# A change to a kernel

A Trainium2 kernel in raw Bass. Each change is traced through the code before it is run; then its result is given, and at the end why.

## The inputs

From the reference program:

~~~python
D_MODEL = 1024
BATCH = 1
SEQ = 512
DEPTH = 2
DEC_BATCH = 8
DEC_SEQ = 4
PAST_LEN = 1024
PAGE_SIZE = 128
N_AB_LAYERS = (DEPTH + 1) // 2
N_C_LAYERS = DEPTH // 2
N_HEADS_A = 8
HEAD_DIM_A = 64
ATTN_W = N_HEADS_A * HEAD_DIM_A
MOBA_BLOCK = 256
MOBA_TOPK = 3
Q_CHUNK = 32
CONV_CH = D_MODEL // 2
CONV_W = 3
IN_AB = 3 * ATTN_W + 3 * CONV_CH
CHUNK_C = 128
N_GROUPS_C = 8
C_WIDTH = D_MODEL
C_GROUP = C_WIDTH // N_GROUPS_C
D_FF = 4 * D_MODEL
EPS = 1e-6
kernel_name = "moba_shortconv_gmlp_hybrid_step"
_drawn_inputs = setup_inputs
def setup_inputs(seed: int = 0) -> dict:
    key = jax.random.key(seed)
    ks = jax.random.split(key, 24)
    n_pages = PAST_LEN // PAGE_SIZE
    n_used = DEC_BATCH * n_pages
    n_pool = n_used + n_used // 4
    page_table = jax.random.permutation(ks[0], n_pool)[:n_used].reshape(DEC_BATCH, n_pages).astype(jnp.int32)
    def nrm(k, shape, scale=1.0):
        return jax.random.normal(k, shape, jnp.float32) * scale
    return {
        "x_prompt": nrm(ks[1], (BATCH, SEQ, D_MODEL)),
        "x_sample": nrm(ks[2], (DEC_BATCH, DEC_SEQ, D_MODEL)),
        "cache_k": nrm(ks[3], (N_AB_LAYERS, n_pool, PAGE_SIZE, N_HEADS_A, HEAD_DIM_A)),
        "cache_v": nrm(ks[4], (N_AB_LAYERS, n_pool, PAGE_SIZE, N_HEADS_A, HEAD_DIM_A)),
        "state_conv": nrm(ks[5], (N_AB_LAYERS, DEC_BATCH, CONV_W - 1, CONV_CH)),
        "page_table": page_table,
        "c_prompt": nrm(ks[6], (BATCH, D_MODEL)),
        "c_sample": nrm(ks[7], (DEC_BATCH, D_MODEL)),
        "norm_g": 1.0 + nrm(ks[8], (DEPTH, 2, D_MODEL), 0.02),
        "w_ada": nrm(ks[9], (DEPTH, D_MODEL, 6 * D_MODEL), D_MODEL ** -0.5),
        "b_ada": nrm(ks[10], (DEPTH, 6 * D_MODEL), 0.02),
        "w_in_ab": nrm(ks[11], (N_AB_LAYERS, D_MODEL, IN_AB), D_MODEL ** -0.5),
        "conv_w": nrm(ks[12], (N_AB_LAYERS, CONV_W, CONV_CH), CONV_W ** -0.5),
        "w_out_ab": nrm(ks[13], (N_AB_LAYERS, ATTN_W + CONV_CH, D_MODEL), (ATTN_W + CONV_CH) ** -0.5),
        "w_in_c": nrm(ks[14], (N_C_LAYERS, D_MODEL, 2 * C_WIDTH), D_MODEL ** -0.5),
        "g_v": 1.0 + nrm(ks[15], (N_C_LAYERS, C_WIDTH), 0.02),
        "w_s": nrm(ks[16], (N_C_LAYERS, N_GROUPS_C, CHUNK_C, CHUNK_C), CHUNK_C ** -0.5),
        "b_s": 1.0 + nrm(ks[17], (N_C_LAYERS, N_GROUPS_C, CHUNK_C), 0.02),
        "w_out_c": nrm(ks[18], (N_C_LAYERS, C_WIDTH, D_MODEL), C_WIDTH ** -0.5),
        "w_ff1": nrm(ks[19], (DEPTH, D_MODEL, D_FF), D_MODEL ** -0.5),
        "w_ff2": nrm(ks[20], (DEPTH, D_FF, D_MODEL), D_FF ** -0.5),
        "g_final": 1.0 + nrm(ks[21], (D_MODEL,), 0.02),
    }
def setup_inputs(seed=0):
    import zlib
    import numpy as np
    out = dict(_drawn_inputs(seed))
    spreads = {}
    factors = {'g_v': 2.883, 'b_s': 7.503, 'g_final': 2.733}
    for name, (base, spread) in spreads.items():
        noise = np.random.default_rng([zlib.crc32(name.encode()), seed]).standard_normal(out[name].shape)
        drawn = base * np.exp(spread * noise) if base else spread * noise
        out[name] = __import__('jax').numpy.asarray(drawn.astype(out[name].dtype))
    for name, factor in factors.items():
        out[name] = (out[name] * factor).astype(out[name].dtype)
    return out
~~~

## The kernel

This version passes the check below. Parts that the changes do not touch are left out, as marked.

~~~python
import concourse.bass as bass
from concourse import mybir
from contextlib import ExitStack
import numpy as np
D = 1024
KC = D // 128
NH, HD = 8, 64
SEQ = 512
NB, NT = 8, 4
PAGE, NPAGES = 128, 8
PAST = PAGE * NPAGES
POOL_PAGES = 80
NTOK = SEQ + NB * NT
# ... lines 14 to 22 left out
def trunk_kernel(nc, a, out):
# ... lines 24 to 42 left out
    y_all = place("y_tok", [128, 5, D], at=H0)
# ... lines 44 to 59 left out
    gf_row = place("gf_row", [128, D], at=A0)
# ... lines 61 to 115 left out
    sq = place("sq", [128, 2, NTOK], at=S0)
# ... lines 117 to 163 left out
    with ctx:
        G = [ctx.enter_context(nc.psum_tensor(f"gemm{i}", [128, 1024], f32)) for i in range(2)]
        XA = ctx.enter_context(nc.psum_tensor("aux_ps", [128, 2, 512], f32))
        ST = ctx.enter_context(nc.psum_tensor("stat_ps", [128, 2, 512], f32))
# ... lines 168 to 176 left out
        ada0_in = [sem(f"ada0_in{k}") for k in range(KC)]
# ... lines 178 to 188 left out
        NORM_KEYS += [("mod", "sq", "acc", "st", "rs") + k for k in (APPLY + EARLY, EARLY, APPLY + EARLY)]
        norm = [{k: sem(f"norm{n}_{k}") for k in keys} for n, keys in enumerate(NORM_KEYS)]
        fin = {k: sem(f"fin_{k}") for k in ("zero", "g", "tp", "cp", "gm", "sq", "rs", "y", "ya")}
        out_done = sem("out_done")
        y_out = sem("y_out")
# ... lines 194 to 226 left out
        def per_row(rows):
            return rows.unsqueeze(2).broadcast_to([128, NB, NT])
        LAST = [(m, None) for m in range(6)] + [(6, 0), (7, 0), (6, 1), (7, 1)]
        TILES = {None: (0, 1, 2, 3, 4), 0: (0, 1), 1: (2, 3, 4)}
        def last_rows(slot, ps):
            return G[slot][:, 256:512] if ps == 0 else G[slot][:, 512:800]
# ... lines 233 to 235 left out
        VB = [XA[:, :, :], ST[:, :, :]]
# ... lines 237 to 266 left out
        ADA1_IN = [(ada0_in[0], 48), (ada0_in[1], 48), (ada0_in[2], 48), (ada0_in[3], 48), (ada_in[0], 16), (ada_in[1], 16),
                   (ada0_in[2], 64), (ada0_in[3], 64)]
        FAST = (1, 2, 3)
        SB0, SB5 = G[0][:, 512 - T0W:512], G[0][:, 512:512 + T0W]
        SB1 = [G[1][:, 512 - T0W:512], G[1][:, 512:512 + T0W]]
        ACT_FORM = [(act_b1, 0, 1), (act_t1, 0, 2), (act_t2, 0, 3), (act_b2, 0, 6), (act_t3, 0, 4), (act_b2, T0W, 6), (None, 0, 5)]
        PAIR_T = [T + 16 * b + 2 * j for T in (T_FF0, T_FF1) for b in FAST for j in range(4)]
        def fast_ix(layer, b):
            return 3 * layer + b - 1
        def w_quarter(buf, p, odd, m):
            return buf[:, p % 2, odd:KC:2, 128 * m:128 * m + 128]
        W_AT = {0: (0, 0), 1: (1, 0), 2: (1, 4), 3: (0, 4), 4: (2, 0), 5: (2, 4), 6: (3, 0)}
        def w_part(buf, k):
            slot, c0 = W_AT[k]
            return buf[:, slot, c0:c0 + 4, :]
        W_RAW = {"b1": (0, (0, 0)), "b21": (3, (1, 0)), "t4": (6, (1, 1))}
        W_SUMS = {"t12": (1, 2, 3), "t3b22": (4, 0, 4)}
        EARLY_FORMS = {"b1": 1, "t12": 2, "b21": 3}
        FIRST_FORMS = {"b1": 1, "b21": 2, "t12": 3}
        def early_form(n, name):
            return 3 * n + (EARLY_FORMS if n % 4 else FIRST_FORMS)[name]
        LATE_FORMS = {"t3b22": 1, "t4": 2}
        EVEN_FORMS, ODD_FORMS = {0: 0, 1: 1, 3: 2, 5: 3}, {1: 0, 2: 1, 4: 2, 6: 3}
        MIX = [0, 4, 5, 1, 6, 2, 7, 3]
        LO_AT = [4, 5, 6, 7, 0, 1, 2, 3]
        def mix_src(c):
            return ab[:, c, :] if c < 4 else ab[:, 8 + c, :]
        block = ctx.enter_context(nc.Block())
        @block.sync
        def _(sp):
            sp.dma_start(c_rows[0:1, :], a["c_prompt"]).then_inc(c_in, 16)
            sp.dma_start(c_rows[1:9, :], a["c_sample"]).then_inc(c_in, 16)
            sp.dma_start(ident[:, :], a["k_ident"]).then_inc(c_in, 16)
            for tt in range(4):
                sp.dma_start(x_tok[:, tt, :], a["x_prompt"][0, 128 * tt:128 * tt + 128, :]).then_inc(x_head if tt < 2 else x_in, 16)
            sp.dma_start(xs_tok[:, :], a["x_sample"].rearrange("b t n -> (b t) n")).then_inc(x_in, 16)
            sp.dma_start(vec_rows[0:96, :], a["b_ada"].rearrange("l (c n) -> (l c) n", n=128)).then_inc(vec_in, 16)
            sp.dma_start(vec_rows[96:128, :], a["norm_g"].rearrange("l s (c n) -> (l s c) n", n=128)).then_inc(vec_in, 16)
            sp.dma_start(vec_rows2[:, :], a["conv_w"].rearrange("l w (c n) -> (l w c) n", n=128)).then_inc(vec_in, 16)
            def load_panel(p, slot, src, wait=True):
                if wait:
                    sp.wait_ge(lo_done, 2 * p - 2)
                sp.dma_start(raw[:, slot, :, :], src).then_inc(raw_in[slot], 16)
            def two_panels(p, view, col, rows=None):
                for s in range(2):
# ... lines 312 to 317 stand in the diff
            load_panel(1, 1, panel["in_ab"][:, :, 256:512], wait=False)
            def load_consts():
                for dst, src in ((dist, "k_dist"), (head_mask, "k_head_mask"), (own_bias, "k_own_bias"), (slopes, "k_slopes"),
                                 (rank4, "k_rank4"), (k_row, "k_row"), (past_off, "k_past_off"),
                                 (slope_row, "k_slope_row"), (rep4, "k_rep4"), (blk_mask, "k_blk_mask"), (tri, "k_tri")):
                    sp.dma_start(dst[:, :], a[src]).then_inc(const_in, 16)
            AB_PANEL = [0, 256, 512, 768, 1024, 1280, 2048, 2304, 2560, 2816, 1536, 1792]
            def ab_panel(p):
                load_panel(p, p % 2, panel["in_ab"][:, :, AB_PANEL[p]:AB_PANEL[p] + 256])
            def k_index(g, quarter):
                m0 = 64 * g + 8 * quarter
                _, page = nc.values_load_multi_w_load_instructions(pages_ix[0:1, m0:m0 + 8], engines=(mybir.EngineType.SP,),
                                                                   min_val=0, max_val=POOL_PAGES - 1)
                return page
            def k_pages(g, quarter, page=None):
                pos = k_pos(g, 8 * quarter)
                page = k_index(g, quarter) if page is None else page
                for i in range(8):
                    sp.wait_ge(page_free, pos + i + 1)
                    sp.dma_start(kv_ring[:, (pos + i) % 8, :],
                                 a["cache_k"][0].rearrange("a p h d -> a p (h d)")[ds(page[i], 1), :, :]
                                 .rearrange("a p n -> (a p) n")).then_inc(pg_in[(pos + i) % 8], 16)
            ab_panel(2)
            sp.wait_ge(ix_in, 16)
            first_pages = k_index(0, 0)
            sp.wait_ge(norm[0]["h"], KC)
            ab_panel(3)
            k_pages(0, 0, first_pages)
            load_consts()
            ab_panel(4)
            k_pages(0, 1)
            k_pages(0, 2)
            ab_panel(5)
            k_pages(0, 3)
            ab_panel(6)
            k_pages(1, 0)
            k_pages(1, 1)
            ab_panel(7)
            k_pages(1, 2)
            k_pages(1, 3)
            ab_panel(8)
            ab_panel(9)
            ab_panel(10)
            ab_panel(11)
            two_panels(12, panel["out_ab"], 0)
            two_panels(14, panel["out_ab"], 512)
            def load_ff(layer, p0):
                for b in range(4):
                    with sp.Fori(0, 2) as i:
                        two_panels(p0 + 8 * b + 2 * i, ff1_v[layer], 1024 * b + 512 * i)
                    with sp.Fori(0, 2) as i:
                        two_panels(p0 + 8 * b + 4 + 2 * i, ff2_v[layer], 512 * i, rows=KC * b)
            load_ff(0, T_FF0 // 2)
            for part, col in ((0, D), (4, 0)):
                with sp.Fori(0, 2) as i:
                    two_panels(T_C // 2 + part + 2 * i, panel["in_c"], col + 512 * i)
# ... lines 374 to 381 stand in the diff
            sp.wait_ge(y_out, 80)
            sp.wait_ge(out_done, 16 * N_STORES)
        @block.gpsimd
        def _(pool):
            def load_parts(c, part):
                pool.wait_ge(ada_used, c - 1)
                pool.dma_start(ada_w[:, c % 2, :].rearrange("p (h n) -> p h n", h=2),
                               ada_half[:, c % 8, part:part + 3:2, :]).then_inc(ada_in[c % 2], 16)
            def load_ada(c, slot, src):
                pool.wait_ge(ada_used, c - 1)
                pool.dma_start(ada_w[:, slot, :], src).then_inc(ada_in[slot], 16)
            ada_half = a["w_ada"][0].rearrange("(k p) (h n) -> p k h n", p=128, n=1024)
            ada_v = [a["w_ada"][l].rearrange("(k p) (g n) -> g p k n", p=128, n=2048) for l in range(2)]
            def add_squares(s, m):
                pool.wait_ge(s["sq"], m + 1)
                if m > 1:
                    pool.wait_ge(s["acc"], m - 1)
                nc.gpsimd.tensor_tensor(ssq[:, :], ssq[:, :], sq[:, m % 2, :], ALU.add).then_inc(s["acc"], 1)
            def norm_apply(nn, chunks=range(KC)):
                s = norm[nn]
                base = SHIFT[nn]
                for c in chunks:
                    if nn == 0 and c == 0:
                        continue
                    if nn == 0 and c == 4:
                        pool.wait_ge(s["mod"], 2)
                    pool.wait_ge(s["u"], c + 1)
                    if nn == 0 and c >= 2:
                        pool.wait_ge(s["h"], c - 1)
                        pool.wait_ge(s["hi"], c - 1)
                    dst = hf[:, c % 2, SEQ:] if nn == 0 else h_all[:, c, SEQ:]
                    nc.gpsimd.tensor_tensor(bt(dst), bt(uu[:, c % 2, SEQ:]),
                                            per_row(amod[:, c, 1:9]), ALU.mult).then_inc(s["sm"], 1)
                    pool.wait_ge(s["sm"], 2 * c + 1)
                    nc.gpsimd.tensor_tensor(bt(dst), bt(dst),
                                            per_row(adaT[:, base + c, 1:9]), ALU.add).then_inc(s["sm"], 1)
            pool.wait_ge(x_head, 32)
            ada_col = a["w_ada"][0].rearrange("(k p) (s h n) -> p k s h n", p=128, h=2, n=512)
            for half in range(2):
                for k in range(KC):
                    pool.dma_start(ADA0[half][k].rearrange("p (s n) -> p s n", s=2),
                                   ada_col[:, k, 0:2, half, :]).then_inc(ada0_in[4 * half + k // 2], 16)
            def load_first(k):
# ... lines 425 to 541 left out
            pool.dma_start(gv_row[:, :], a["g_v"].broadcast_to([128, D])).then_inc(gm_in, 16)
            pool.dma_start(bs_row[:, :, :].rearrange("p g t -> p (g t)"),
                           a["b_s"].rearrange("l g t -> l (g t)").broadcast_to([128, D])).then_inc(gm_in, 16)
# ... lines 545 to 552 left out
            pool.dma_start(gf_row[:, :], a["g_final"].rearrange("(a n) -> a n", a=1).broadcast_to([128, D])).then_inc(fin["g"], 16)
        @block.scalar
        def _(act):
            A = nc.scalar.activation
            def split_hi(u):
# ... lines 558 to 561 left out
                A(w_hi[:, s, :, :], raw[:, (s // 2) % 2, :, 128 * (s % 2):128 * (s % 2) + 128], ACT.Copy).then_inc(hi_done, 1)
# ... lines 563 to 568 left out
            def copy_out(t, slot, dst, idx):
                act.wait_ge(unit_done, UD0 + t + 1)
                A(dst[:, ds(idx, 1), :], gall[slot].unsqueeze(1), ACT.Copy).then_inc(psum_free, 1)
            def relu_at(n, which):
                return 8 * (n // 12 + 1) + 2 * n + which
            def form_hi(n, name):
# ... lines 575 to 585 left out
                if name in W_RAW:
                    act.wait_ge(raw_in[p % 2], 16 * (p // 2 + 1))
                    A(w_part(w_hi, k), w_quarter(raw, p, *src), ACT.Copy).then_inc(done, 1)
                else:
                    act.wait_ge(ws_add, WS_ADD0 + 4 * n + W_SUMS[name][2])
                    A(w_hi[:, slot, :, :], w_sum[:, src:src + 2, :, :].rearrange("p a k n -> p (a k) n"), ACT.Copy).then_inc(done, 1)
            def forms_even_hi(layer, i):
# ... lines 593 to 595 left out
                A(act_b1[:, i, 0, :], h_all[:, 2 * i, 0:T0W], ACT.Copy).then_inc(act_hi, 1)
                act.wait_ge(t_add, T_ADD0 + 4 * Q + 1)
                A(act_t1[:, i, 0, :], t_sum[:, 0, :], ACT.Copy).then_inc(act_hi, 1)
            def forms_odd_hi(layer, i):
                Q, s = 4 * layer + i, norm[1 + 2 * layer]
                act.wait_ge(t_add, T_ADD0 + 4 * Q + 2)
                A(act_t2[:, i, 0, :], t_sum[:, 1, :], ACT.Copy, scale=-1.0).then_inc(act_hi, 1)
                act.wait_ge(t_add, T_ADD0 + 4 * Q + 3)
                A(act_t3[:, i, 0, :], t3_sum[:, i, 1, :], ACT.Copy).then_inc(act_hi, 1)
                act.wait_ge(t_add, T_ADD0 + 4 * Q + 4)
                A(act_t4[i][:, 0, :], t4_sum[i][:, 1, :], ACT.Copy).then_inc(act_hi, 1)
# ... lines 607 to 609 left out
                A(act_b2[:, i, 0, :], h_all[:, 2 * i + 1, :], ACT.Copy).then_inc(act_hi, 1)
            def fast_up(layer, b):
                B = fast_ix(layer, b)
                def seed(n, t):
                    act.wait_ge(prod, PROD0 + 5 * n + 1)
                    act.wait_ge(psum_free, t if n % 4 > 1 else PAIR_T[4 * B] + 2)
                    A(SB1[n % 2], SB0, ACT.Copy).then_inc(bank_cp, 1)
                def keep_p5(n):
                    act.wait_ge(prod, PROD0 + 5 * n + 2)
                    act.wait_ge(c22_sum, C22_SUM0 + n)
                    A(p_cp[:, 0, :], SB5, ACT.Copy).then_inc(bank_cp, 1)
                def keep_u2(n, t):
                    act.wait_ge(prod, PROD0 + 5 * n + 3)
                    act.wait_ge(psum_free, t + 1)
                    A(p_cp[:, 1, :], SB1[n % 2], ACT.Copy).then_inc(bank_cp, 1)
# ... lines 625 to 674 left out
            def ada_copy(g, dst=ada_sb):
                act.wait_ge(ada_used, 8 * g + 8)
                act.wait_ge(ada_tp, g)
                A(dst[:, :], AP[:, :], ACT.Copy).then_inc(ada_copied, 1)
            def square(s, m):
                if m == 0:
                    A(ssq[:, :], x[:, m, :], ACT.Square).then_inc(s["sq"], 1)
# ... lines 682 to 684 left out
                A(sq[:, m % 2, :], x[:, m, :], ACT.Square).then_inc(s["sq"], 1)
# ... lines 686 to 690 left out
            def y_hi(s, c):
                act.wait_ge(s["y"], 2 * c + 2)
                A(hn[:, c, 0, 0:NTOK], uu[:, c % 2, :], ACT.Copy).then_inc(s["yh"], 1)
            def shift_hi(nn, T, groups):
                act.wait_ge(ada_T, groups)
                act.wait_ge(unit_done, UD0 + T)
                A(hn[:, :, 0, NTOK:NTOK + NROW], adaT[:, SHIFT[nn]:SHIFT[nn] + KC, :], ACT.Copy)
                A(hn[:, :, 0, NTOK + NROW:NTOK + NROW + 1], adaT[:, SHIFT[nn]:SHIFT[nn] + KC, 0:1],
                  ACT.Copy).then_inc(norm[nn]["sh"], 1)
# ... lines 700 to 717 left out
            def early_relu(q, s, j, m, n, between=None):
# ... lines 719 to 726 left out
                A(hid[:, ds(m, 1), 0, :], rel[:, s % 2, :].unsqueeze(1), ACT.Square).then_inc(relu_hi, 1)
# ... lines 728 to 732 left out
            def apply_chunk(nn, c):
# ... lines 734 to 744 left out
                A(hn[:, c, 0, 0:NTOK], hf[:, c % 2, :], ACT.Copy).then_inc(s["hi"], 1)
# ... lines 746 to 749 left out
            A(c_tr[:, :, :], AP[:, 0:72].rearrange("p (k r) -> p k r", r=9), ACT.Copy).then_inc(act_c, 1)
# ... lines 751 to 763 left out
            A(rstd[:, 0:SEQ], ST[:, 0, :], ACT.Copy).then_inc(norm[0]["rs"], 1)
            A(rstd[:, SEQ:], ST[:, 1, 0:32], ACT.Copy).then_inc(norm[0]["rs"], 1)
            act.wait_ge(half_pe, 1)
            A(ada_sb[:, 0:256], AP[:, 0:256], ACT.Copy).then_inc(half_cp, 1)
# ... lines 768 to 772 left out
            A(ada_sb[:, 256:512], AP[:, 256:512], ACT.Copy).then_inc(ada_copied, 1)
# ... lines 774 to 786 left out
            def k_even(g, n):
# ... lines 788 to 791 left out
                A(kT[:, :, b, 128 * pg:128 * pg + 128], KTB[0].rearrange("p (r n) -> p r n", r=4), ACT.Copy).then_inc(kt_act, 1)
# ... lines 793 to 795 left out
            def p_copy(g, i):
                act.wait_ge(p_pe, 3 * g + i + 1)
                if i < 2:
                    A(pT[:, g, 4 * i:4 * i + 4, :], TP.rearrange("p (j n) -> p j n", j=4), ACT.Copy).then_inc(p_act, 1)
                else:
                    A(pT_own[:, g, :], TP[0:16, 0:128], ACT.Copy).then_inc(p_act, 1)
# ... lines 802 to 816 left out
            for i in range(4):
                act.wait_ge(tma_pe, i + 1)
                dst = v_own if i < 2 else k_own
                A(dst[:, i % 2, :], TP[0:16, :], ACT.Copy).then_inc(tma_ev, 1)
# ... lines 821 to 825 left out
            for t in range(13, 18):
                if t == 17:
                    act.wait_ge(cv_pe, 1)
                    A(st_T[:, :, :].rearrange("p c r -> p (c r)"), TP[:, 0:64], ACT.Copy).then_inc(cv_ev, 1)
# ... lines 830 to 833 left out
            for i in range(8):
                act.wait_ge(tmb_pe, i + 1)
                dst = k_tok if i < 4 else v_tok
                A(dst[:, i % 4, :], TMB[i], ACT.Copy).then_inc(tmb_ev, 1)
# ... lines 838 to 843 left out
            def mix(n0, n1):
                for c in MIX[n0:n1]:
# ... lines 846 to 849 left out
                    A(mix_hi_t[:, c, :], mix_src(c), ACT.Copy).then_inc(mix_hi, 1)
# ... lines 851 to 853 left out
            def turned(h):
                for n, j in enumerate((2, 0)):
                    act.wait_ge(a_tp, 4 * h + 3 + n)
                    if h >= 2:
                        act.wait_ge(a_o, h // 2)
                    if h == 1:
                        act.wait_ge(out_done, 16 * 12)
                    A(PT[h % 2][:, PTO[j]:PTO[j] + 512 - 128 * j], PTB[h % 2][j][:, 0:512 - 128 * j], ACT.Copy).then_inc(a_ev, 1)
            split_hi(ahead(4, 2))
            copy_out(18, 0, ab, idx_of(18))
            exps(0)
            split_hi(ahead(4, 3))
            exps(1)
            for p in range(NH // 2):
                turned(2 * p)
                turned(2 * p + 1)
                if p == 0:
                    copy_out(19, 0, ab, idx_of(19))
                    split_hi(ahead(5, 0))
                if p == 2:
                    mix(0, 2)
                if p in (1, 2):
                    copy_out(20 + p, 0, ab, idx_of(20 + p))
                if p == 2:
                    mix(2, 5)
                if p < 3:
                    exps(2 * p + 2)
                if p == 3:
                    mix(5, 7)
                act.wait_ge(a_o, p + 1)
                A(ab[:, p, 0:SEQ], OUTB, ACT.Copy).then_inc(a_out, 1)
                if p < 3:
                    exps(2 * p + 3)
                if p == 0:
                    copy_out(20, 0, ab, idx_of(20))
                elif p < 3:
                    split_hi(ahead(5, p))
                if p == 2:
                    copy_out(23, 0, ab, 15)
            mix(7, KC)
            split_hi(ahead(5, 3))
            act.wait_ge(cv_pe, 2)
            A(cv_out[:, :], TP[0:18, :], ACT.Copy).then_inc(cv_ev, 1)
            act.wait_ge(out_done, 16 * 12)
            resid_and_y(T_OUT, 1, 3)
            def token_chunk(n):
                c, ps = LAST[n]
# ... lines 901 to 910 stand in the diff
                    m = 128 if tt < 4 else 32
                    src = VB[n % 2][:, 0, 128 * tt:128 * tt + 128] if tt < 4 else VB[n % 2][0:32, 1, 0:128]
                    ins = A(fin_junk[0:m, tt, :], src, ACT.Square, scale=D ** -0.5, accum_out=fin_ss[0:m, c, tt:tt + 1])
                ins.then_inc(fin["sq"], 1)
            def last_rstd(ps):
                t0, t1 = TILES[ps][0], TILES[ps][-1] + 1
                act.wait_ge(fin["rs"], 3 * ps + 1)
                A(fin_r[:, 1, t0:t1], fin_r[:, 0, t0:t1], ACT.Ln, bias=eps_t[:, 0:1]).then_inc(fin["rs"], 1)
                act.wait_ge(fin["rs"], 3 * ps + 2)
                A(fin_r[:, 2, t0:t1], fin_r[:, 1, t0:t1], ACT.Exp, scale=-0.5).then_inc(fin["rs"], 1)
            def ff(layer, T0):
                q0 = T0 // 4
                ada = layer == 0
                for s in range(8):
                    if s == 7 and ada:
                        ada_copy(3)
                    early_relu(q0 + s // 4, s % 4, 32 * layer + s, s, 8 * layer + s,
                               (lambda: scaled_chunk(1 + 2 * layer, s - 1)) if s else None)
                def down(b):
                    n = 4 * fast_ix(layer, b + 1)
                    for s in range(8):
                        t = T0 + 16 * b + 8 + s
                        if s < 5:
                            step_none(t // 4, t % 4)
                        elif s == 5:
                            form_hi(n, "b1")
                            form_hi(n, "b21")
                        else:
                            form_hi(n, "t12" if s == 6 else "t3b22")
                        if b == 0 and s == 0:
                            scaled_chunk(1 + 2 * layer, KC - 1)
                        if b == 0 and s in ODD_FORMS:
                            forms_odd_hi(layer, ODD_FORMS[s])
                        if b == 0 and s in EVEN_FORMS:
                            forms_even_hi(layer, EVEN_FORMS[s])
                down(0)
                for b in FAST:
                    fast_up(layer, b)
                    if b < 3:
                        down(b)
                if layer == 0:
                    resid_and_y(T0 + 56, 2, 4)
                    return
                act.wait_ge(fin["zero"], 1)
                for n in range(len(LAST)):
                    t = T0 + 56 + n
                    if t + LA < T_END:
                        step_none(t // 4, t % 4)
                    if n >= 1:
                        token_chunk(n - 1)
                    if n == 8:
                        last_rstd(0)
                token_chunk(9)
                last_rstd(1)
# ... lines 965 to 970 stand in the diff
            for t in range(T_C, T_C + 8):
                step_none(t // 4, t % 4)
            def v_rms(tt):
                m = 128 if tt < 4 else 32
                act.wait_ge(v_pe, tt + 1)
                if tt:
                    act.wait_ge(v_act, 3 * tt)
                A(junk[0:m, :], VB[tt % 2][0:m, :, :].rearrange("p a n -> p (a n)"), ACT.Square,
                  accum_out=vst[0:m, 0, tt:tt + 1]).then_inc(v_act, 1)
                act.wait_ge(v_act, 3 * tt + 1)
                A(vst[0:m, 1, tt:tt + 1], vst[0:m, 0, tt:tt + 1], ACT.Ln, bias=eps_t[0:m, 0:1], scale=1.0 / D).then_inc(v_act, 1)
                act.wait_ge(v_act, 3 * tt + 2)
                A(vst[0:m, 2, tt:tt + 1], vst[0:m, 1, tt:tt + 1], ACT.Exp, scale=-0.5).then_inc(v_act, 1)
            for tt in (0, 1):
                v_rms(tt)
            step_none((T_C + 8) // 4, 0)
            for tt in (2, 3, 4):
                v_rms(tt)
            for m in range(8):
                if m:
                    step_none((T_C + 8 + m) // 4, m % 4)
                act.wait_ge(gt_t, 5 * m + 5)
                A(hid[:, m, 0, :], gated[:, :], ACT.Copy).then_inc(g_hi, 1)
            act.wait_ge(out_done, 16 * N_STORES)
            resid_and_y(T_OUTC, 3, 6)
            norm_rstd(norm[3])
            ff(1, T_FF1)
        @block.vector
        def _(dve):
            V = nc.vector
            def split_lo(u):
                q, s = u
                dve.wait_ge(hi_done, 4 * q + s + 1)
                V.tensor_tensor(w_lo[:, s, :, :], raw[:, (s // 2) % 2, :, 128 * (s % 2):128 * (s % 2) + 128],
                                w_hi[:, s, :, :].bitcast(f32), ALU.subtract).then_inc(lo_done, 1)
            def ahead(q, s):
                return (q + (s + LA) // 4, (s + LA) % 4)
            def step_copy(q, s):
                split_lo(ahead(q, s))
            def step_resid(q, s, r, m, gate, last=False, between=None):
                t = 4 * q + s
                if not last:
                    split_lo(ahead(q, s))
# ... lines 1014 to 1025 left out
            def ada_turn(g):
                dve.wait_ge(ada_tp, g + 1)
                for m in range(4):
                    ins = V.tensor_tensor(
                        adaT[:, ds(16 * g, 16), :].rearrange("p (j m) r -> p j m r", m=4)[:, :, m, :],
                        TP[:, 128 * m:128 * m + 128].rearrange("p (j r) -> p j r", j=4)[:, :, 0:9],
                        vec[:, ds(16 * g, 16)].rearrange("p (j m) -> p j m", m=4)[:, :, m].unsqueeze(2).broadcast_to([128, 4, 9]),
                        ALU.add)
                ins.then_inc(ada_T, 1)
            def norm_mod(nn, groups):
# ... lines 1036 to 1038 left out
                V.scalar_tensor_tensor(amod[:, :, :], adaT[:, base + 8:base + 16, :], 1.0,
                                       vec[:, 96 + 8 * nn:104 + 8 * nn].unsqueeze(2).broadcast_to([128, KC, 9]),
# ... lines 1041 to 1053 left out
            def turn_parts(g, bases):
                dve.wait_ge(ada_tp, g + 1)
                for m in range(4):
                    for half, base in enumerate(bases):
                        ins = V.tensor_tensor(
                            adaT[:, base:base + 8, :].rearrange("p (j m) r -> p j m r", m=4)[:, :, m, :],
                            TP[:, 128 * m:128 * m + 128].rearrange("p (j r) -> p j r", j=4)[:, 2 * half:2 * half + 2, 0:9],
                            vec[:, base:base + 8].rearrange("p (j m) -> p j m", m=4)[:, :, m].unsqueeze(2).broadcast_to([128, 2, 9]),
# ... lines 1062 to 1075 left out
            def resid_and_y(T, nn, groups, r0, gate):
# ... lines 1077 to 1086 left out
                for m in range(KC):
                    t = T + m
                    def between():
# ... lines 1090 to 1096 left out
                        if nn == 2 and m == 4:
                            dve.wait_ge(w_pe, 1)
                            for half in range(2):
                                V.tensor_tensor(ws_T[:, 4 * half:4 * half + 4, :],
                                                XA[:, half, :].rearrange("p (g t) -> p g t", g=4),
                                                tri[:, :].unsqueeze(1).broadcast_to([128, 4, 128]), ALU.mult).then_inc(w_dve, 1)
# ... lines 1103 to 1105 left out
            def early_relu(q, s, j, jn, m, n):
# ... lines 1107 to 1121 left out
                V.tensor_tensor(hid[:, ds(m, 1), 1, :], ffv[:, :].unsqueeze(1),
# ... lines 1123 to 1145 left out
            def half_turn(half):
                dve.wait_ge(half_pe, 2) if half == 0 else dve.wait_ge(ada_tp, 1)
                for m in range(2):
                    for part in range(2):
                        base = 8 * part + 4 * half
                        ins = V.tensor_tensor(
# ... lines 1152 to 1154 left out
                            vec[:, base:base + 4].rearrange("p (j m) -> p j m", m=2)[:, :, m].unsqueeze(2).broadcast_to([128, 2, 9]),
# ... lines 1156 to 1159 left out
                V.scalar_tensor_tensor(amod[:, c0:c0 + 4, :], adaT[:, 8 + c0:12 + c0, :], 1.0,
                                       vec[:, 96 + c0:100 + c0].unsqueeze(2).broadcast_to([128, 4, 9]),
# ... lines 1162 to 1188 left out
            def spread_q():
                dve.wait_ge(psum_free, 2 + 4)
                dve.wait_ge(q_rdy, 1)
                for g in range(2):
                    for hh in range(2):
                        rows = slice(64 * hh, 64 * hh + 64)
# ... lines 1195 to 1213 left out
            def two_blocks(g, i):
# ... lines 1215 to 1220 left out
                did(g, V.scalar_tensor_tensor(s_sb[:, 512 * i:512 * i + 512].rearrange("p (b n) -> p b n", b=2),
                                              k_row[:, :].unsqueeze(1).broadcast_to([128, 2, 256]), slope_row[:, 0:1],
# ... lines 1223 to 1240 left out
            def block_maxima(g):
                for blk in range(4):
                    cols = s_sb[:, 256 * blk:256 * blk + 256]
                    did(g, V.tensor_tensor_reduce(out=cols, in0=cols, in1=sm[:, g, 20 + blk:21 + blk].broadcast_to([128, 256]),
# ... lines 1245 to 1264 left out
            def place_o(g):
                dve.wait_ge(o2_pe, g + 1)
                for hh in range(2):
                    rows = slice(64 * hh, 64 * hh + 64)
# ... lines 1269 to 1462 left out
                for j in range(4):
                    n, t = 4 * B + j, PAIR_T[4 * B + j]
                    if j:
                        form_lo(n, "t3b22")
                    if j < 3:
                        weight_sums(n + 1)
                    form_lo(n, "t4")
                    if j:
                        hid_lo(n - 1)
                    if j < 3:
                        form_lo(n + 1, "b1")
                        form_lo(n + 1, "t12")
                    sum_c22(n)
                    if j < 3:
                        form_lo(n + 1, "b21")
                    else:
                        split_lo((u // 4, 0))
                    sum_c12(n, t)
                split_lo((u // 4, 1))
                hid_lo(4 * B + 3)
                split_lo((u // 4, 2))
            def part_resid(t, ps, m, r, gate):
                slot = t % 2
                if t + LA < T_END:
                    split_lo(((t + LA) // 4, (t + LA) % 4))
                dve.wait_ge(unit_done, UD0 + t + 1)
                dve.wait_ge(psum_free, t + 2)
                rows = last_rows(slot, ps)
                xp = x[:, m, 256 * ps:256 * ps + 256]
                if ps == 0:
                    V.scalar_tensor_tensor(xp, rows, adaT[:, gate + m, 0:1], xp, ALU.mult, ALU.add).then_inc(psum_free, 1)
                    return
                V.tensor_tensor(bt(rtmp[:, :]), bt(rows[:, 256:288]), per_row(adaT[:, gate + m, 1:9]),
                                ALU.mult).then_inc(res_tmp, 1)
                V.scalar_tensor_tensor(xp, rows[:, 0:256], adaT[:, gate + m, 0:1], xp, ALU.mult, ALU.add).then_inc(res_tmp, 1)
                dve.wait_ge(res_tmp, 2 * r + 1)
                V.tensor_tensor(x[:, m, SEQ:], x[:, m, SEQ:], rtmp[:, :], ALU.add).then_inc(psum_free, 1)
            def gain(n):
                c, ps = LAST[n]
                cols = slice(128 * c, 128 * c + 128)
                t0, t1 = {None: (0, 4), 0: (0, 2), 1: (2, 4)}[ps]
                dve.wait_ge(fin["cp"], n + 1)
                if ps != 0:
# ... lines 1506 to 1511 stand in the diff
                V.tensor_reduce(fin_r[:, 0, t0:t1], fin_ss[:, :, t0:t1].rearrange("p c t -> p t c"), AX.X,
                                ALU.add).then_inc(fin["rs"], 1)
            def last_scale(tt, ps):
                m = 128 if tt < 4 else 32
                dve.wait_ge(fin["gm"], 8 + 2 * ps)
                dve.wait_ge(fin["rs"], 3 * ps + 3)
                V.tensor_scalar(y_all[0:m, tt, :], y_all[0:m, tt, :], fin_r[0:m, 2, tt:tt + 1], None,
                                ALU.mult).then_inc(fin["y"], 1)
            def ff(layer, T0, R0):
                J = 32 * layer
                q0 = T0 // 4
                gate = 48 * layer + 40
                nn = 1 + 2 * layer
                dve.wait_ge(norm[nn]["rs"], 2)
                for s in range(8):
                    early_relu(q0 + s // 4, s % 4, 32 * layer + s, 32 * layer + s, s, 8 * layer + s)
                    front(nn, s)
                ada = layer == 0
                if ada:
                    ada_turn(3)
                def down(b):
                    n = 4 * fast_ix(layer, b + 1)
                    for s in range(8):
                        t = T0 + 16 * b + 8 + s
                        def between():
                            if s < 5:
                                split_lo(ahead(t // 4, t % 4))
                            elif s == 5:
                                form_lo(n, "b1")
                                form_lo(n, "b21")
                            else:
                                form_lo(n, "t12" if s == 6 else "t3b22")
                            if b == 0 and s in ODD_FORMS:
                                forms_odd(layer, ODD_FORMS[s])
                            if b == 0 and s in EVEN_FORMS:
                                forms_even(layer, EVEN_FORMS[s])
                            if s == 4:
                                dve.wait_ge(norm[nn]["hf"], KC)
                                dve.wait_ge(norm[nn]["sm"], 2 * KC)
                                weight_sums(n, last=False)
                            if s == 5:
                                weight_sums(n, first=False)
                        step_resid(t // 4, t % 4, R0 + 8 * b + s, s, gate, last=True, between=between)
                        if ada and b == 2 and s == 2:
                            ada_turn(4)
                down(0)
                for b in FAST:
                    fast_up(layer, b)
                    if b < 3:
                        down(b)
                if ada:
                    resid_and_y(T0 + 56, 2, 4, R0 + 24, gate)
                    return
                V.memset(fin_ss[:, :, :], 0.0).then_inc(fin["zero"], 1)
                dve.wait_ge(fin["g"], 16)
                for n, (m, ps) in enumerate(LAST):
                    t = T0 + 56 + n
                    if ps is None:
                        step_resid(t // 4, t % 4, R0 + 24 + m, m, gate, last=t + LA >= T_END)
                    else:
                        part_resid(t, ps, m, R0 + 24 + m, gate)
                    if n == 8:
                        last_scale(0, 0)
                        last_scale(1, 0)
                    if n >= 1 and n != 8:
                        gain(n - 1)
# ... lines 1578 to 1585 stand in the diff
            dve.wait_ge(norm[2]["rs"], 2)
            n_v = [0]
            def v_did(ins):
                n_v[0] += 1
                ins.then_inc(v_t, 1)
            for m in range(KC):
                t = T_C + m
                step_copy(t // 4, t % 4)
                dve.wait_ge(unit_done, UD0 + t + 1)
                v_did(V.tensor_tensor(v_T[:, m, :], gall[t % 2], rstd_c[:, :], ALU.mult))
                v_did(V.tensor_copy(b_col[:, t % 2, :], gb[t % 2]))
                dve.wait_ge(v_t, n_v[0])
                dve.sem_inc(psum_free, 1)
                v_did(V.tensor_scalar(v_T[:, m, 0:SEQ], v_T[:, m, 0:SEQ], b_col[:, t % 2, 0:1], None, ALU.add))
                v_did(V.tensor_tensor(bt(v_T[:, m, SEQ:]), bt(v_T[:, m, SEQ:]), per_row(b_col[:, t % 2, 1:9]), ALU.add))
            assert n_v[0] == 4 * KC
            dve.wait_ge(w_pe, 2)
            V.tensor_tensor(ws_blk[:, :, :].rearrange("p g (b t) -> p g b t", t=NT),
                            AP[0:32, 0:32].rearrange("p (g t) -> p g t", t=NT).unsqueeze(2).broadcast_to([32, 8, 8, NT]),
                            blk_mask[:, :].rearrange("p (b t) -> p b t", t=NT).unsqueeze(1).broadcast_to([32, 8, 8, NT]),
                            ALU.mult).then_inc(w_dve, 1)
            dve.wait_ge(gm_in, 32)
            def v_norm(tt):
                m = 128 if tt < 4 else 32
                dve.wait_ge(v_act, 3 * tt + 3)
                dst = vn[:, tt, :] if tt < 4 else vns[:, :]
                V.scalar_tensor_tensor(dst, VB[tt % 2][0:m, :, :].rearrange("p a n -> p (a n)"), vst[0:m, 2, tt:tt + 1],
                                       gv_row[0:m, :], ALU.mult, ALU.mult).then_inc(v_dve, 1)
            def gate(g):
                dve.wait_ge(g_pe, g + 1)
                V.tensor_tensor(gate_s[:, g % 2, 0:SEQ].rearrange("p (a n) -> p a n", n=128),
                                VB[g % 2][:, 0, :].rearrange("p (a n) -> p a n", n=128),
                                bs_row[:, g, :].unsqueeze(1).broadcast_to([128, 4, 128]), ALU.add).then_inc(g_s, 1)
                V.tensor_tensor(bt(gate_s[:, g % 2, SEQ:]), bt(VB[g % 2][:, 1, 0:32]),
                                bs_row[:, g, 0:NT].unsqueeze(1).broadcast_to([128, NB, NT]), ALU.add).then_inc(g_s, 1)
            for tt in (0, 1):
                v_norm(tt)
            split_lo(ahead((T_C + 8) // 4, 0))
            for tt in (2, 3, 4):
                v_norm(tt)
            gate(0)
            for m in range(8):
                t = T_C + 8 + m
                if m:
# ... lines 1630 to 1652 left out
        def _(pe):
# ... lines 1654 to 1709 left out
            def norm_stats(s):
                pe.wait_ge(s["acc"], 6)
                pe.wait_ge(s["sq"], 7)
                for out, cols in zip(STB, (slice(0, T0W), slice(T0W, NTOK))):
                    mm(out, ones[:, :], ssq[:, cols], start=True, stop=False)
                pe.wait_ge(s["sq"], 8)
                for out, cols in zip(STB, (slice(0, T0W), slice(T0W, NTOK))):
                    ins = mm(out, ones[:, :], sq[:, 1, cols], start=False, stop=True)
# ... lines 1718 to 1726 left out
            def half_products(half, ks=range(KC)):
                if half:
                    pe.wait_ge(half_cp, 1)
                for k in ks:
                    pe.wait_ge(ada0_in[4 * half + k // 2], 32)
# ... lines 1732 to 1798 left out
            def quarter_scores(g, quarter):
# ... lines 1800 to 1803 left out
                cols = slice(256 * (quarter % 2), 256 * (quarter % 2) + 256)
                for pr in range(4):
                    for b in range(4):
                        ins = mm(ST[32 * b:32 * b + 32, quarter // 2, cols], q_bd[:, g, pr, 32 * b:32 * b + 32],
# ... lines 1808 to 1915 left out
            def score(p, e, i):
                rows = slice(64 * e, 64 * e + 64)
# ... lines 1918 to 2001 left out
            def token_turn(n, T):
                c, ps = LAST[n]
                pe.wait_ge(psum_free, 2 + T + n + 1)
                if n >= 2:
                    pe.wait_ge(fin["sq"], n - 1)
                for tt in TILES[ps]:
                    if tt < 4:
                        ins = tr(VB[n % 2][:, 0, 128 * tt:128 * tt + 128], tok(x, c, tt), ident[:, :])
                    else:
                        ins = tr(VB[n % 2][0:32, 1, 0:128], x[:, c, SEQ:], ident[:, :])
                ins.then_inc(fin["tp"], 1)
            def part_unit(t, m, ps, k_turn, turn):
                cols = slice(0, 256) if ps == 0 else slice(256, NTOK)
                if ps == 0:
                    pe.wait_ge(lo_done, t + 1)
                pe.wait_ge(psum_free, t + 1)
                for k in range(KC):
                    if k == k_turn:
                        token_turn(turn, T_FF1 + 56)
                    for w, part in ((w_hi, 0), (w_hi, 1), (w_lo, 0)):
                        ins = mm(last_rows(t % 2, ps), w[:, m % 4, k, :], hid[:, k, part, cols],
# ... lines 2023 to 2060 left out
            def ff(layer, T0, nn):
# ... lines 2062 to 2106 left out
                for n, (m, ps) in enumerate(LAST):
                    t = T0 + 56 + n
                    if ps is None:
# ... lines 2110 to 2115 left out
                    else:
                        part_unit(t, m, ps, 3 if n == 8 else 5, n - 1)
# ... lines 2118 to 2122 left out
            def v_turn(tt):
# ... lines 2124 to 2128 left out
                for ch in range(KC):
                    m = 128 if tt < 4 else 32
                    src = tok(v_T, ch, tt) if tt < 4 else v_T[:, ch, SEQ:]
                    ins = tr(VB[tt % 2][0:m, ch // 4, 128 * (ch % 4):128 * (ch % 4) + 128], src, ident[:, :])
                ins.then_inc(v_pe, 1)
            def spatial(g):
# ... lines 2135 to 2137 left out
                for tt in range(4):
                    mm(VB[g % 2][:, 0, 128 * tt:128 * tt + 128], vn[:, tt, 128 * g:128 * g + 128], ws_T[:, g, :],
                       start=True, stop=True)
                mm(VB[g % 2][:, 1, 0:32], vns[:, 128 * g:128 * g + 128], ws_blk[:, g, :], start=True, stop=True).then_inc(g_pe, 1)
# ... lines 2142 to 2155 left out
def kernel(x_prompt, x_sample, cache_k, cache_v, state_conv, page_table, c_prompt, c_sample, norm_g, w_ada, b_ada,
# ... lines 2157 to 2170 left out
    consts = {
# ... lines 2172 to 2175 left out
        "k_row": _np.broadcast_to(_np.arange(256) - 255, (128, 256)),
        "k_slope_row": (slope[row_h] / SCALE)[:, None],
        "k_past_off": -(PAST + row_t[:, None] - 256 * _np.arange(4)[None, :] - 255) * slope[row_h][:, None] / SCALE,
        "k_slopes": _np.broadcast_to(slope / SCALE, (128, NH)),
        "k_rank4": _np.broadcast_to(_np.arange(1, 5), (128, 4)),
# ... lines 2181 to 2198 left out
    shapes = [("y_prompt", (1, SEQ, D)), ("y_sample", (NB, NT, D)),
# ... lines 2200 to 2207 left out
~~~

## The check

Each version is built for the chip and then run in the instruction-level simulator with its race detector on. The run must end, and the outputs must be finite and agree with the reference within bounds. A version can fail by a data race, a semaphore race, a deadlock, NaN or inf, wrong values, a read of memory that it has not written, or a refusal by the build. The simulator fills memory that was never written with NaN and refuses most reads of bytes that still belong to an earlier tile. The race detector takes semaphore waits and drains, with what follows from them, as order. Queue order serves between TensorE's matmuls and transposes, except in the row-tile case below; on another engine it does not order a compute instruction's write after an earlier compute instruction's read, whatever the distance. It also counts as data races, when nothing orders them, two engines on one PSUM bank and 32-partition quadrant, reads included; two matmuls from different row tiles of one tiling mode into one bank and quadrant; and two Pool instructions in which different Q7 cores both read or both write the same 16 partitions, the cores being counted from each operand's start partition. A wait on an engine's compute instruction covers its earlier compute instructions. Most reads of SBUF or PSUM bytes last written under another tensor's name are refused, padding included.

## Change 1, to the kernel above

~~~diff
--- before.py
+++ after.py
@@ -312,6 +312,7 @@
                     src = view[:, :, ds(col + 256 * s, 256)] if rows is None else view[:, ds(rows, KC), ds(col + 256 * s, 256)]
                     load_panel(p + s, s, src)
             sp.wait_ge(x_head, 32)
+            sp.wait_ge(ada0_in[1], 32)
             load_panel(0, 0, panel["in_ab"][:, :, 0:256], wait=False)
             sp.dma_start(pages_ix[:, :], a["page_order"]).then_inc(ix_in, 16)
             sp.wait_ge(ada0_in[5], 32)
@@ -374,8 +375,8 @@
             with sp.Fori(0, 2) as i:
                 two_panels(T_OUTC // 2 + 2 * i, panel["out_c"], 512 * i)
             load_ff(1, T_FF1 // 2)
-            for tt in range(4):
-                sp.wait_ge(fin["ya"], 1) if tt == 3 else sp.wait_ge(fin["y"], tt + 1)
+            for tt in range(3):
+                sp.wait_ge(fin["y"], tt + 1)
                 sp.dma_start(out["y_prompt"][0, 128 * tt:128 * tt + 128, :], y_all[:, tt, :]).then_inc(y_out, 16)
             sp.wait_ge(fin["y"], 4)
             sp.dma_start(out["y_sample"].rearrange("b t n -> (b t) n"), y_all[0:32, 4, :]).then_inc(y_out, 16)
@@ -901,10 +902,11 @@
                 act.wait_ge(fin["tp"], n + 1)
                 cols = slice(128 * c, 128 * c + 128)
                 t0, t1 = {None: (0, 4), 0: (0, 2), 1: (2, 4)}[ps]
-                if ps != 0:
-                    A(y_all[0:32, 4, cols], VB[n % 2][0:32, 1, 0:128], ACT.Copy)
-                A(y_all[:, t0:t1, cols], VB[n % 2][:, 0, 128 * t0:128 * t1].rearrange("p (t n) -> p t n", n=128),
-                  ACT.Copy).then_inc(fin["cp"], 1)
+                if n < len(LAST) - 1:
+                    if ps != 0:
+                        A(y_all[0:32, 4, cols], VB[n % 2][0:32, 1, 0:128], ACT.Copy)
+                    A(y_all[:, t0:t1, cols], VB[n % 2][:, 0, 128 * t0:128 * t1].rearrange("p (t n) -> p t n", n=128),
+                      ACT.Copy).then_inc(fin["cp"], 1)
                 if n:
                     act.wait_ge(fin["sq"], n)
                 for tt in TILES[ps]:
@@ -965,6 +967,8 @@
                 act.wait_ge(fin["gm"], 10)
                 act.wait_ge(fin["rs"], 6)
                 A(y_all[:, 3, :], y_all[:, 3, :], ACT.Copy, scale=fin_r[:, 2, 3:4]).then_inc(fin["ya"], 1)
+                act.wait_ge(fin["ya"], 1)
+                act.dma_start(out["y_prompt"][0, 384:512, :], y_all[:, 3, :]).then_inc(y_out, 16)
             norm_rstd(norm[1])
             ff(0, T_FF0)
             norm_rstd(norm[2], rstd_c)
@@ -1506,6 +1510,14 @@
                     V.tensor_tensor(y_all[0:32, 4, cols], y_all[0:32, 4, cols], gf_row[0:32, cols], ALU.mult)
                 V.tensor_tensor(y_all[:, t0:t1, cols], y_all[:, t0:t1, cols],
                                 gf_row[:, cols].unsqueeze(1).broadcast_to([128, t1 - t0, 128]), ALU.mult).then_inc(fin["gm"], 1)
+            def gain_turned(n):
+                c, ps = LAST[n]
+                cols = slice(128 * c, 128 * c + 128)
+                t0, t1 = (2, 4)
+                dve.wait_ge(fin["sq"], n + 1)
+                V.tensor_tensor(y_all[0:32, 4, cols], VB[n % 2][0:32, 1, 0:128], gf_row[0:32, cols], ALU.mult)
+                V.tensor_tensor(y_all[:, t0:t1, cols], VB[n % 2][:, 0, 128 * t0:128 * t1].rearrange("p (t n) -> p t n", n=128),
+                                gf_row[:, cols].unsqueeze(1).broadcast_to([128, t1 - t0, 128]), ALU.mult).then_inc(fin["gm"], 1)
             def last_sum(ps):
                 t0, t1 = TILES[ps][0], TILES[ps][-1] + 1
                 dve.wait_ge(fin["sq"], 8 + 2 * ps)
@@ -1578,8 +1590,8 @@
                     if n == 7:
                         gain(7)
                         last_sum(0)
-                gain(9)
                 last_sum(1)
+                gain_turned(9)
                 last_scale(2, 1)
                 last_scale(4, 1)
             ff(0, T_FF0, 8)
~~~

### Trace

**Step 1. Hunks in order.**
1. SP: adds `sp.wait_ge(ada0_in[1], 32)` between the `x_head` wait and panel 0's load. Semaphore `ada0_in[1]`.
2. SP: the store loop covers tiles 0 to 2 on `fin["y"]`. The tile 3 store and its `fin["ya"]` wait leave SP. Semaphore `y_out`.
3. ACT, `token_chunk`: for n = 9 the copies to `y_all` and the `fin["cp"]` increment go away. The squares stay.
4. ACT, end of `ff(1)`: a wait on `fin["ya"]`, then the DMA of `y_all[:, 3, :]` to rows 384:512, incrementing `y_out`.
5. DVE: new `gain_turned`, reading PSUM `VB[n % 2]` and `gf_row`, writing `y_all`, incrementing `fin["gm"]`.
6. DVE tail: `gain(9); last_sum(1)` becomes `last_sum(1); gain_turned(9)`.

**Step 2. The SP wait: can it hang?** The pool does `pool.wait_ge(x_head, 32)` and then issues sixteen DMAs with `.then_inc(ada0_in[4 * half + k // 2], 16)`. For half 0, k = 2 and k = 3 both give index 1, so it reaches 16 + 16 = 32. `x_head` comes from SP's tt = 0 and 1 loads, issued well before the new wait. The pool's printed loop has no wait of its own between them. SP therefore only starts panel 0 later. Its consumers wait on `raw_in[0]`, and nothing feeding `ada0_in[1]` depends on panel 0 in the printed lines.

**Step 3. Can another increment meet that wait?** `ADA1_IN` contains `(ada0_in[1], 48)`, so a third DMA increments this semaphore later. The question is whether 32 could be reached by one early DMA plus the third. The PE does `pe.wait_ge(ada0_in[4 * half + k // 2], 32)` for k = 2 and 3 before its first-layer products. The issue of the third DMA is in left-out lines. If it reuses a buffer the PE reads, it follows that PE wait, and then 32 has already been reached by the first two alone. The PE holds the same threshold on the same semaphore, so SP's wait has the same meaning as an existing one. A later increment whose DMA is issued only after a wait has seen those 32 cannot make a `wait_ge` of 32 mean less. The residual doubt is only the unseen issue line.

**Step 4. Store counts.** SP now issues tiles 0, 1 and 2 and the sample rows: 4 × 16 = 64. ACT adds 16, so the total is 80, and `sp.wait_ge(y_out, 80)` needs all five in full. No intermediate value of `y_out` is waited on, so shared counting by DMAs in flight, which the Trainium skill's DMA page warns of, does no harm here.

SP waits `fin["y"]` at 1, 2, 3, 4. DVE calls `last_scale` on 0, 1, 2, 4 in that order, so 3 covers tile 2 and 4 covers tile 4. The pairing holds.

**Step 5. The ACT store.** The ACT scale of tile 3 ends in `.then_inc(fin["ya"], 1)`, and issue order would not be enough for a DMA reading its result. `act.wait_ge(fin["ya"], 1)` stands directly before the DMA, so the data has been written. Shapes: source [128, 1024], destination rows 384:512 of 1024 columns. The DMA page permits DMAs issued from ACT, on the hardware generator, with no cast or accumulate. The destination rows are disjoint from SP's. No SP wait on `ya` is left, and none is needed. Nothing rewrites `y_all` tile 3 afterwards in the printed code.

**Step 6. Does anyone still need the tenth `fin["cp"]`?** `gain(n)` waits `n + 1`. The remaining calls are: loop n = 1 to 7 gives gain(0) to gain(6), n = 7 also gives gain(7), n = 8 none, and n = 9 gives gain(8). The highest wait is 9, and ACT increments for n = 0 to 8, nine times. `token_turn` waits on `psum_free` and `fin["sq"]`, not `cp`. Nothing printed waits for 10.

**Step 7. `fin["gm"]`.** gain(0) to gain(8) give 9 and `gain_turned(9)` gives 10. `last_scale(0, 0)` waits 8, reached by gain(7) before n = 8. `last_scale(2, 1)`, `last_scale(4, 1)` and ACT's tile 3 scale wait 10. The increment is on the second multiply of `gain_turned`, and a wait on it covers the first.

**Step 8. Cycle check on the tail.** DVE finishes `part_resid` for n = 9, raising `psum_free`. PE's `token_turn(9)` waits `2 + T + 10` and `fin["sq"]` ≥ 8, then raises `tp` to 10. ACT's `token_chunk(9)` waits `tp` 10 and `sq` 9, squares, and gives `sq` 10. DVE's `last_sum(1)` waits `8 + 2` = 10 and raises `rs` from 3 to 4; the 3 was already seen by `last_scale(0, 0)`. ACT's `last_rstd(1)` waits 4, gives 5, waits 5, gives 6. DVE meanwhile runs `gain_turned(9)`, needing only `sq` 10. Then `last_scale(2, 1)` waits `gm` 10 and `rs` 6. Every wait has a producer ahead of it; ACT's `gm` 10 wait stands after `last_rstd(1)`, so there is no cycle.

**Step 9. PSUM conflict in `gain_turned`.** n = 9 gives `VB[1]`, which is `ST`, banks 0 and 1. ACT's squares for tiles 2, 3 and 4 read the same banks and quadrants. The Trainium skill's PSUM page makes even a read against a read by two engines a collision. DVE waits `fin["sq"]` ≥ 10, and that increment sits on the last square after the loop over `TILES[1]` = (2, 3, 4), covering the earlier ones. ACT's later work, `last_rstd` and the tile 3 scale, is in SBUF. The PE's writes precede through `tp` 10, and n = 9 is the last turn. Lines 2118 to 2122 are left out, but a turn after index 9 has no entry in `LAST`. The engines are separated by the `sq` wait.

**Step 10. Operands.** `LAST[9]` = (7, 1), so cols = 896:1024. First multiply: PSUM [32, 128], SBUF [32, 128], output [32, 128]. Second: `VB[1][:, 0, 256:512]` as [128, 2, 128], `gf_row` broadcast to the same, output `y_all[:, 2:4, cols]`. Each has a single PSUM input. All operands are f32 as printed for ST, and all start at partition 0. The PSUM bytes were written by the turn's transposes for tiles 2, 3 and 4. `gf_row` was waited by `dve.wait_ge(fin["g"], 16)`.

**Step 11. Bytes of `y_all`.** It lies at `H0`, over older data. Columns 896:1024 of tiles 2, 3 and 4 are now first written by DVE rather than ACT. Could older readers be unfinished? `sq` 10 covers all earlier ACT instructions, the PE's through `tp` 10, and DVE's own earlier reads through `psum_free`, PE, ACT and back. That closes the write after read despite queue order not serving on DVE. Neither multiply overlaps the other's output. Then `last_scale` reads columns 0:896, written by ACT and multiplied by DVE under `cp` waits, plus these; `gm` 10 orders them all.

**Step 12. Values.** Copy followed by multiplication becomes multiplication from PSUM: the same product. The squares still read the unscaled transposes, and `gain_turned` does not write PSUM. The sum for tiles 2 to 4 is unchanged.

**Step 13. Weighing.** No fault was found. The riskiest new access is DVE's read of `ST` beside ACT's squares, closed by `dve.wait_ge(fin["sq"], n + 1)`. The ACT store is closed by its `fin["ya"]` wait. The unseen third increment of `ada0_in[1]` is the remaining doubt. The version is forecast to pass.

Verdict before the run: it passes the check (chance of passing: 91 in 100).

### Result

The version passed the check. It also gave the right result on a Trainium2 chip.

## Why change 1 passed

A near version failed with a data race:

~~~text
PsumBankConflict: PSUM bank conflict (core 0): Activation READ(stat_ps) and the earlier DVE READ(stat_ps) both use PSUM bank 6, partitions 0-31, and nothing orders them: the earlier instruction is DVE instruction #1389 and engine Activation is only synchronized with DVE instructions through #1385.
Prior Instruction I-8143 : DVE TensorTensor out=[dt.float32@y_tok_55_set+2944:[[5120, 128], [1024, 2], [1, 128]]] in=[dt.float32@stat_ps_set+256:[[1024, 128], [1, 256]], dt.float32@gf_row_70_set+896:[[1024, 128], [0, 2], [1, 128]]] op=AluOpType.mult  update:S[fin_gm]++1
[cut]
~~~

From that version to this one:

~~~diff
--- before.py
+++ after.py
@@ -1515,5 +1515,5 @@
                 cols = slice(128 * c, 128 * c + 128)
                 t0, t1 = (2, 4)
-                dve.wait_ge(fin["tp"], n + 1)
+                dve.wait_ge(fin["sq"], n + 1)
                 V.tensor_tensor(y_all[0:32, 4, cols], VB[n % 2][0:32, 1, 0:128], gf_row[0:32, cols], ALU.mult)
                 V.tensor_tensor(y_all[:, t0:t1, cols], VB[n % 2][:, 0, 128 * t0:128 * t1].rearrange("p (t n) -> p t n", n=128),
@@ -1591,6 +1591,6 @@
                         gain(7)
                         last_sum(0)
+                last_sum(1)
                 gain_turned(9)
-                last_sum(1)
                 last_scale(2, 1)
                 last_scale(4, 1)
~~~

The place most easily broken is the new PSUM read on DVE. `LAST[9]` is (7, 1), and `VB[n % 2]` for n = 9 is `ST`, so `gain_turned(9)` reads the banks that ACT's last squares in `token_chunk(9)` read. The rule, stated by the check and by the Trainium skill's PSUM page, is that two engines on one bank and 32-partition quadrant collide, reads included.

`dve.wait_ge(fin["sq"], n + 1)` keeps it right: the tenth increment sits on the last square after the loop over tiles 2, 3 and 4, so ACT is done with `ST` first.

The near version waited on `fin["tp"]` instead, which shows only that the PE's transposes are done and which releases ACT's squares at the same moment. Its message names an Activation read of `stat_ps` and instruction I-8143, a DVE multiply from `stat_ps_set+256` and `gf_row` at +896 into `y_tok`, both on bank 6, partitions 0-31, with nothing ordering them. That is the second multiply of `gain_turned(9)`; the Activation read is one of the squares of tiles 2 and 3 in `token_chunk(9)`, the only ACT reads of that bank left once `fin["tp"]` is 10, since `token_turn(9)` waits for the squares up to n = 7 and n = 8 uses `XA`. The order of `last_sum(1)` and `gain_turned(9)` also differs, and `last_sum(1)` itself waits for `fin["sq"]` ≥ 8 + 2 = 10, so standing first on DVE it holds `gain_turned(9)` back in the same way. Either differing line removes the collision; the run does not separate them.

The trace in hindsight. The forecast was right. Step 9 decided it, naming the read-against-read collision and the `sq` wait that closes it. Step 9's "banks 0 and 1" is right only as a count inside `ST`; the message puts the collision in `stat_ps` at PSUM bank 6. Recounted: `gm` 9 + 1 = 10, `cp` nine increments against a highest wait of 9, `y_out` 64 + 16 = 80, `rs` 3 to 6, and `sq` 10. Step 3 rested on the left-out issue of the third `ada0_in[1]` DMA, and step 9 partly on the left-out lines after `part_unit`; the pass settles both doubts for the simulator, and the chip run gave the right result.

To carry over. When a copy out of PSUM is replaced by a second engine reading the bank directly, check that its wait covers the other engine's last read of that bank and quadrant, not only the write that filled it.
